# A change to a kernel

A Trainium2 kernel in raw Bass. Each change is traced through the code before it is run; then its result is given, and at the end why.

## The inputs

From the reference program:

~~~python
D_MODEL = 1024
BATCH = 1
SEQ = 1024
DEPTH = 1
EXPAND = 2
D_INNER = EXPAND * D_MODEL
D_CONV = D_INNER // 2
D_RET = D_INNER - D_CONV
RET_HEADS = 4
RET_QK_DIM = 256
RET_V_DIM = D_RET // RET_HEADS
CONV_WIDTH = 31
CHUNK = 128
ROPE_BASE = 10000.0
NORM_EPS = 1e-6
N_IN = 3 * D_CONV + 2 * RET_HEADS * RET_QK_DIM + 2 * D_RET
_first_inputs = first_inputs
_narrow_inputs = first_inputs
CHUNK_2 = 64
D_MIX = D_MODEL
HEAD_DIM = 64
GROUP_W = D_MIX // 4
A_GROUPS = GROUP_W // HEAD_DIM
A_BLOCK = 128
B_HEADS = GROUP_W // HEAD_DIM
B_PREV_CHUNKS = 8
B_BAND = (B_PREV_CHUNKS + 1) * CHUNK_2
REL_CLIP = 128
C_HEADS = GROUP_W // HEAD_DIM
IDX_HEADS = 8
IDX_DIM = 64
TOPK_MAX = 256
Q_BLOCK = 128
T5_BUCKETS = 32
T5_MAX_DIST = 128
N_MEM = 256
M_HEADS = GROUP_W // HEAD_DIM
DEEPNORM_ALPHA = (2 * DEPTH) ** 0.25
DEEPNORM_BETA = (8 * DEPTH) ** -0.25
LN_EPS = 1e-5
D_IN = sum(SPLITS)
_first_inputs_2 = second_inputs
_narrow_inputs_2 = second_inputs
CHUNK_3 = 64
D_FF = 2816
def setup_inputs(seed=0):
    out = dict(first_inputs(seed))
    for name, value in second_inputs(seed + 1).items():
        if name != "x":
            out[name + "_2"] = value
    for name, value in third_inputs(seed + 2).items():
        if name != "x":
            out[name + "_3"] = value
    return out
def setup_inputs(seed=0):
    import zlib
    import numpy as np
    out = dict(_drawn_inputs(seed))
    spreads = {}
    factors = {}
    for name, (base, spread) in spreads.items():
        noise = np.random.default_rng([zlib.crc32(name.encode()), seed]).standard_normal(out[name].shape)
        drawn = base * np.exp(spread * noise) if base else spread * noise
        out[name] = __import__('jax').numpy.asarray(drawn.astype(out[name].dtype))
    for name, factor in factors.items():
        out[name] = (out[name] * factor).astype(out[name].dtype)
    return out
~~~

## The kernel

This version passes the check below. Parts that the changes do not touch are left out, as marked.

~~~python
from contextlib import ExitStack
import numpy as np
import concourse.bass as bass
from concourse import mybir
F32 = mybir.dt.float32
F32R = mybir.dt.float32r
I32 = mybir.dt.int32
ACT = mybir.ActivationFunctionType
ALU = mybir.AluOpType
AXX = mybir.AxisListType.X
P = 128
S = 1024
D = 1024
KT = D // P
TT = S // P
HALF = 512
CONV_W = 31
PAD = CONV_W - 1
HEADS = 4
RET_DK = 256
NEG = -1.0e30
LOWEST = -3.0e38
TOPK = 256
BAND = 640
MEM = 256
D_FF = 2816
FT = D_FF // P
# ... lines 28 to 32 left out
COL = {}
# ... lines 34 to 42 left out
class Count:
    def __init__(self, eng, sem):
        self.eng, self.sem, self.n = eng, sem, 0
    def then(self, ins):
        self.n += 1
        ins.then_inc(self.sem, 1)
        self.eng.wait_ge(self.sem, self.n)
    def mark(self, ins):
        self.n += 1
        ins.then_inc(self.sem, 1)
    def settle(self):
        self.eng.wait_ge(self.sem, self.n)
def bcast(ap, offset, n, reps=P):
    return bass.AP(ap.tensor, offset, [[0, reps], [1, n]])
def build(nc, a, out):
    top = ExitStack()
    held = []
    def sem(name):
        held.append(nc.alloc_semaphore(name))
        return held[-1]
# ... lines 63 to 66 left out
    def at(kb, name, shape, dt=F32):
        size = 4 * int(np.prod(shape[1:]))
        assert kb * 1024 + size <= 206 * 1024, (name, kb, size)
        return nc.alloc_sbuf_tensor_at(name, shape, dt, offset=17 * 1024 + int(kb * 1024))
    with top:
        cols = at(0, "cols", [P, N_COLS])
        ident = at(2.5, "ident", [P, P])
# ... lines 74 to 79 left out
        pair = [top.enter_context(nc.psum_tensor(f"pair{i}", [P, 2, HALF], F32)) for i in range(4)]
# ... lines 81 to 83 left out
        def flat(pr):
            return pr[:, :, :].rearrange("p a b -> p (a b)")
# ... lines 86 to 117 left out
            def _(sp):
                sp.dma_start(cols[:], a["cols"]).then_inc(consts_in, 16)
                sp.dma_start(ident[:], a["ident"]).then_inc(consts_in, 16)
                sp.dma_start(adab[:], bcast(a["ada_b"], 0, 3 * D)).then_inc(consts_in, 16)
                for k in range(KT):
                    if k >= 3:
                        sp.wait_ge(ada_used, k - 2)
                    sp.dma_start(ada[:, k % 3, :], a["ada_w"][k * P:(k + 1) * P, :]).then_inc(ada_in[k % 3], 16)
                first_tiles(sp, a["w_conv"], 0, glu_w)
# ... lines 127 to 235 left out
        def products(bank, w, x, k, n_k, first=True, last=True):
# ... lines 237 to 491 left out
        rs = at(205.375, "rs", [P, 4, HEADS])
        qk_in = [sem(f"qk_in{s}") for s in range(2)]
        ret_in, gate_in, sc_mm, sc_ok = sem("ret_in"), sem("gate_in"), sem("sc_mm"), sem("sc_ok")
        kt_mm, kd_ok, o_mm, st_mm, st_ok = sem("kt_mm"), sem("kd_ok"), sem("o_mm"), sem("st_mm"), sem("st_ok")
        var_ok, rstd_ok, on_ok, ot_mm, ot_ok, gated = (sem("var_ok"), sem("rstd_ok"), sem("on_ok"), sem("ot_mm"),
                                                       sem("ot_ok"), sem("gated"))
# ... lines 498 to 520 left out
                def transposes(c):
                    pe.wait_ge(on_ok, HEADS * (c + 1))
                    if c:
                        pe.wait_ge(ot_ok, KT * c)
                    for j in range(KT):
                        last = nc.tensor.transpose(pair[0][:, j // 4, j % 4 * P:(j % 4 + 1) * P],
                                                   onorm[:, j // 2, j % 2 * P:(j % 2 + 1) * P], ident[:])
                    last.then_inc(ot_mm, 1)
# ... lines 529 to 628 left out
            def _(pool):
                for c in range(TT):
                    pool.wait_ge(ot_ok, KT * (c + 1))
                    pool.wait_ge(gate_in, 16 * (c + 1))
                    y = yrT[:, :, c * P:(c + 1) * P]
                    nc.gpsimd.tensor_tensor(y, y, gate_c[:], ALU.mult).then_inc(gated, 1)
# ... lines 635 to 648 left out
        with nc.Block() as block:
            @block.sync
            def _(sp):
                load_tiles(sp, a["conv_pw"], 2, KT - 2, pw_w, pw_split, 2)
            @block.gpsimd
            def _(pool):
                pool.sem_inc(pw_split, 2)
                split_tiles(pool, pw_parts, KT, pw_w, pw_hi, pw_split, pw_mm, 0)
# ... lines 657 to 680 left out
            def _(act):
# ... lines 682 to 688 left out
                for k in range(KT):
                    act.wait_ge(scaled_ok, k + 1)
                    nc.scalar.activation(cT[:, k, :], cT[:, k, :], ACT.Silu, bias=col("conv_ln_b", k),
                                         scale=col("conv_ln_g", k)).then_inc(act_ok, 1)
# ... lines 693 to 723 left out
        def project_out(tag, lhs, w_tile, w_order, w_loads, res_src, xt, tmp, small, g_bc, b_bc, g_src, b_src, dst,
                        hT=None, alpha=None, bias=None, first_norm=None,
                        prefetch=None, early=None):
# ... lines 727 to 730 left out
            norm_in, norm_sd, h_ok, tr_mm, tr_ok, h_out = (sem(tag + "_var"), sem(tag + "_sd"), sem(tag + "_h"),
                                                           sem(tag + "_tr"), sem(tag + "_trok"), sem(tag + "_hout"))
            own, rms_sq, lo_ok = sem(tag + "_dve"), sem(tag + "_sq"), sem(tag + "_lo")
# ... lines 734 to 759 left out
                    def transposes(t):
                        pe.wait_ge(h_ok, t + 1)
                        if t:
                            pe.wait_ge(lo_ok if parts else tr_ok, t)
                        for k in range(KT):
                            last = nc.tensor.transpose(pair[2][:, k // 4, k % 4 * P:(k % 4 + 1) * P],
                                                       xt[:, t % ring, k * P:(k + 1) * P], ident[:])
                        last.then_inc(tr_mm, 1)
# ... lines 768 to 856 left out
        h2 = nc.dram_tensor("h2", (S, D), F32, kind="Internal").ap()
# ... lines 858 to 864 left out
        project_out("out1", lambda k, t: (ycT if k < KT else yrT)[:, k % KT, t * P:(t + 1) * P],
                    lambda k: w_out_sb[:, k, :], range(2 * KT),
                    [(w_out_sb[:, k:k + 2, :], a["w_out"][:, k:k + 2, :], k) for k in range(0, 2 * KT, 2)], a["x"], xt1, tmp1, small1, lg_bc, lb_bc, a["ln_in_g"], a["ln_in_b"],
                    h2, hT=h2T, first_norm=(gate_bc, fg_bc, a["final_g"]),
                    prefetch=lambda sp: first_tiles(sp, a["w_ch2"], T2["iq"][0], ix_w))
# ... lines 870 to 872 left out
        vm = at(43, "vm", [P, 2, MEM])
# ... lines 874 to 877 left out
        chT = at(84, "chT", [P, 25, S])
# ... lines 879 to 884 left out
        SC_AT = {t: sum((u + 1) * P for u in range(2, t)) for t in range(2, TT)}
# ... lines 886 to 897 left out
        groups = [("a_u", 2, ACT.Gelu_apprx_tanh, 1.0), ("a_g", 2, ACT.Silu, 1.0), ("bq", 2, ACT.Identity, 0.125),
# ... lines 899 to 903 left out
        with nc.Block() as block:
            @block.sync
            def _(sp):
                load_tiles(sp, a["w_ch2"], chan("iq", 2), 2, ix_w, ix_mm, 2)
                sp.wait_ge(ix_mm, 5)
                sp.dma_start(wt[:, 0, :, :], a["w_ch2"][chan("ik"), :, :].rearrange("p (k c) -> p k c", k=KT))\
                    .then_inc(ix_w[0], 16)
                load_tiles(sp, a["w_ch2"], 0, 16, p2_w, p2_mm, 0)
                load_tiles(sp, a["w_ch2"], 20, 4, p2_w, p2_mm, 16)
            @block.gpsimd
            def _(pool):
                pool.dma_start(w_row[:], a["w_row2"][:, :, NR:N_R2]).then_inc(row_in, 16)
                pool.dma_start(b_row[:], a["b_row2"]).then_inc(row_in, 16)
                pool.dma_start(mem_sb[:], a["mem"].rearrange("(m p) d -> p m d", p=P)).then_inc(mem_in, 16)
                pool.dma_start(w_km[:], a["w_km"].rearrange("o p k -> p o k")).then_inc(mem_in, 16)
                pool.dma_start(w_vm[:], a["w_vm"]).then_inc(mem_in, 16)
                pool.wait_ge(row_mm, TT)
                pool.dma_start(w_row[:], a["w_row2"][:, :, 0:NR]).then_inc(row2_in, 16)
                pool.wait_ge(row2_in, 16)
            @block.tensor
            def _(pe):
# ... lines 925 to 939 left out
                pe.sem_inc(ix_mm, 2)
# ... lines 941 to 949 left out
                pe.sem_inc(p2_mm, 2)
# ... lines 951 to 986 left out
            def _(act):
                def row_evacuation(step, n):
                    for t in range(TT):
                        j = step * TT + t
                        act.wait_ge(row_mm, j + 1)
                        nc.scalar.activation(row2[:, t, n * NR:(n + 1) * NR], pair[2 + j % 4 // 2][:, j % 2, 0:NR],
                                             ACT.Copy).then_inc(row_ok, 1)
                act.sem_inc(ix_out, 2)
                act.wait_ge(bq_ok, 1)
                for i in range(5):
                    o = chan("iq", i) if i < 4 else chan("ik")
                    act.wait_ge(ix_mm, i + 3)
                    nc.scalar.activation(chT[:, o, :], flat(pair[i % 2]), ACT.Identity, bias=col("b_in_2", o),
                                         scale=0.125 if i < 4 else 1.0).then_inc(ix_out, 1)
                row_evacuation(0, 1)
                for n, (t, g) in enumerate(logits):
# ... lines 1003 to 1006 left out
                    nc.scalar.activation(relu[:, n % 2, 0:w], flat(pair[n % 4])[:, 0:w], ACT.Relu).then_inc(relu_ok, 1)
                row_evacuation(1, 0)
                for m in range(2):
                    act.wait_ge(memT_mm, m + 1)
                    nc.scalar.activation(memT[:, :, m * P:(m + 1) * P],
                                         flat(pair[m]).rearrange("p (k s) -> p k s", s=P), ACT.Copy).then_inc(memT_ok, 1)
                for i in range(4):
                    act.wait_ge(kv_mm, i + 1)
                    nc.scalar.activation((kmT if i < 2 else vm)[:, i % 2, :], pair[2 + i // 2][:, i % 2, 0:MEM],
                                         ACT.Copy).then_inc(kv_ok, 1)
                act.wait_ge(acc_ok, len(logits))
                act.sem_inc(p2_out, 2)
                n = 0
                for name, count, func, scale in groups:
                    for i in range(count):
                        o = chan(name, i)
                        act.wait_ge(p2_mm, n + 3)
                        nc.scalar.activation(chT[:, o, :], flat(pair[n % 2]), func, bias=col("b_in_2", o),
                                             scale=scale).then_inc(p2_out, 1)
                        n += 1
            @block.vector
            def _(dve):
# ... lines 1029 to 1035 left out
                for n, (t, g) in enumerate(logits):
                    w = (t + 1) * P
                    sc = choice[:, SC_AT[t]:SC_AT[t] + w]
# ... lines 1039 to 1042 left out
                    else:
                        dve.wait_ge(acc_ok, n)
                        nc.vector.scalar_tensor_tensor(sc, relu[:, n % 2, 0:w], iws[:, t, g:g + 1], sc, ALU.mult,
                                                       ALU.add).then_inc(acc_ok, 1)
# ... lines 1047 to 1052 left out
                for t in range(2, TT, 2):
                    pairs = [(topv[:, 8 * i:8 * i + 8], choice[:, SC_AT[t + i]:SC_AT[t + i] + (t + i + 1) * P])
                             for i in range(2)]
                    for n in range(TOPK // 8):
                        for best, sc in pairs:
                            if n:
                                dve.wait_ge(top_step, done - 1)
                            nc.vector.max(best, sc).then_inc(top_step, 1)
                            done += 1
                        for best, sc in pairs:
                            dve.wait_ge(top_step, done - 1)
                            nc.vector.match_replace(out=sc, in_to_replace=best, in_values=sc,
                                                    imm_value=LOWEST).then_inc(top_step, 1)
                            done += 1
                    for _, sc in pairs:
                        dve.wait_ge(top_step, done - 1)
                        nc.vector.tensor_scalar(sc, sc, LOWEST, NEG, ALU.is_gt, ALU.mult).then_inc(top_step, 1)
                        done += 1
        mixedT = at(52, "mixedT", [P, KT, S])
# ... lines 1072 to 1081 left out
        with nc.Block() as block:
            @block.sync
            def _(sp):
                sp.dma_start(wsT[:], a["a_wsT"]).then_inc(a_in, 16)
                sp.dma_start(a_g_bc[:], bcast(a["a_ln_g"], 0, MEM)).then_inc(a_in, 16)
                sp.dma_start(a_b_bc[:], bcast(a["a_ln_b"], 0, MEM)).then_inc(a_in, 16)
                sp.dma_start(a_row[:], a["a_bs"]).then_inc(a_in, 16)
            @block.scalar
            def _(act):
                nc.scalar.activation(row2[:, :, 0:MEM], row2[:, :, 0:MEM], ACT.Gelu_apprx_tanh).then_inc(a_gelu, 1)
                act.wait_ge(a_mv, 1)
                nc.scalar.activation(sda, mva[:, :, 1], ACT.Sqrt, bias=eps5[:]).then_inc(a_sd, 1)
            @block.vector
            def _(dve):
                chain = Count(dve, a_own)
# ... lines 1097 to 1099 left out
                for t in range(TT):
                    chain.mark(nc.vector.bn_stats(st6a[:, t, :], row2[:, t, 0:MEM]))
                chain.settle()
# ... lines 1103 to 1106 left out
                for t in range(TT):
                    chain.mark(nc.vector.scalar_tensor_tensor(row2[:, t, 0:MEM], row2[:, t, 0:MEM], mva[:, t, 0:1],
                                                              a_g_bc[:], ALU.subtract, ALU.mult))
                dve.wait_ge(a_sd, 1)
                chain.mark(nc.vector.reciprocal(rva, sda))
                chain.settle()
                for t in range(TT):
                    nc.vector.scalar_tensor_tensor(row2[:, t, 0:MEM], row2[:, t, 0:MEM], rva[:, t:t + 1], a_b_bc[:],
                                                   ALU.mult, ALU.add).then_inc(a_v_ok, 1)
                for c in range(2):
                    dve.wait_ge(a_mm, TT * (c + 1))
                    chain.then(nc.vector.tensor_tensor(mixedT[:, c, :], flat(pair[c]), chT[:, chan("a_u", c), :],
                                                       ALU.mult))
                    chain.then(nc.vector.tensor_tensor(mixedT[:, c, :], mixedT[:, c, :], chT[:, chan("a_g", c), :],
                                                       ALU.mult))
            @block.tensor
            def _(pe):
                pe.wait_ge(ws_ok, 1)
                for c in range(2):
                    for t in range(TT):
                        pe.wait_ge(a_v_ok, t + 1)
                        for i in range(2):
                            g = 2 * c + i
                            o = pair[c][64 * i:64 * i + 64, t // 4, t % 4 * P:(t % 4 + 1) * P]
                            nc.tensor.matmul(o, ones_row[:, 0:64], a_row[:, g * P:(g + 1) * P], start=True, stop=False)
# ... lines 1132 to 1303 stand in the diff
            return a["w_i3"][:, n, :]
# ... lines 1305 to 1312 stand in the diff
                    prefetch=lambda sp: load_rows(sp, w_i, 0, 2, p3_w, None), early=(wo2_early, 32))
        clear_semaphores(keep=p3_w)
        p3 = at(16, "p3", [P, 2 * KT, S])
        masks = at(80, "masks", [P, LEVELS + 1, P], I32)
        vi = at(116, "vi", [P, TT, HALF])
        p3_parts = (at(156.5, "p3_hi", [P, 2, KT, P], F32R), at(164.5, "p3_lo", [P, 2, KT, P], F32R))
        win = [at(148 + 4.125 * i, f"win{i}", [P, S + 16]) for i in range(2)]
        pool_inv = at(15, "pool_inv", [P, 4, 16])
        pool_w = at(13, "pool_w", [P, 4, P])
        lbs = at(4.25, "lbs", [P, 8, 4])
        p3_mm, p3_out, p3_hi, p3_split, i_mm, i_out = sem("p3_mm"), sem("p3_out"), sem("p3_hi_ok"), sem("p3_split"), sem("i_mm"), sem("i_out")
        c3_in, win_step, lb_dve, lb_act = sem("c3_in"), sem("win_step"), sem("lb_dve"), sem("lb_act")
        with nc.Block() as block:
            @block.sync
            def _(sp):
                load_rows(sp, w_i, 2, KT, p3_w, p3_split)
                load_tiles(sp, a["w_ch3"], 0, 2 * KT, p3_w, p3_split, KT)
            @block.gpsimd
            def _(pool):
                pool.dma_start(masks[:], a["levels"]).then_inc(c3_in, 16)
                pool.dma_start(pool_inv[:], a["pool_inv"]).then_inc(c3_in, 16)
                pool.dma_start(pool_w[:], a["pool_w"]).then_inc(c3_in, 16)
                pool.sem_inc(p3_split, 2)
                split_rows(pool, p3_parts, KT, p3_w, p3_hi, p3_split, p3_mm)
                split_tiles(pool, p3_parts, 2 * KT, p3_w, p3_hi, p3_split, p3_mm, KT)
                pool.wait_ge(c3_in, 48)
            @block.tensor
            def _(pe):
                pe.sem_inc(p3_mm, 2)
                multiply_rows(pe, p3_parts, h3T, KT, p3_split, p3_mm, i_mm, i_out)
                pe.wait_ge(i_out, 4)
                multiply_split(pe, p3_parts, h3T, 2 * KT, p3_split, p3_mm, p3_out, KT, 0)
            @block.scalar
            def _(act):
                act.sem_inc(p3_out, 2)
                for t in range(TT):
                    act.wait_ge(i_mm, t + 1)
                    nc.scalar.activation(vi[:, t, :], pair[t // 2][:, t % 2, :], ACT.Copy).then_inc(i_out, 1)
                act.wait_ge(lb_dve, 4)
                nc.scalar.activation(lbs[:, 1:3, :], lbs[:, 1:3, :], ACT.Exp).then_inc(lb_act, 1)
                for n, func in ((0, ACT.Copy), (1, ACT.Silu), (2, ACT.Sigmoid), (3, ACT.Silu)):
                    with act.Fori(0, 2) as i:
                        for s in range(2):
                            act.wait_ge(p3_mm, i * 2 + (KT + 4 * n + s + 3))
                            nc.scalar.activation(p3[:, bass.ds(i * 2 + (4 * n + s), 1), :], flat(pair[s]),
                                                 func).then_inc(p3_out, 1)
            @block.vector
            def _(dve):
                own = Count(dve, lb_dve)
                lb0, lb1 = col("hgrn_lb")[:, 0:4], col("hgrn_lb")[:, 4:8]
                own.then(nc.vector.tensor_tensor(lbs[:, 0, :], lb0, lb1, ALU.max))
                own.then(nc.vector.tensor_tensor(lbs[:, 1, :], lb0, lbs[:, 0, :], ALU.subtract))
                own.then(nc.vector.tensor_tensor(lbs[:, 2, :], lb1, lbs[:, 0, :], ALU.subtract))
                own.then(nc.vector.memset(win[0][:, 0:16], 0.0))
                own.then(nc.vector.memset(win[1][:, 0:16], 0.0))
                dve.wait_ge(lb_act, 1)
                own.then(nc.vector.tensor_tensor(lbs[:, 3, :], lbs[:, 1, :], lbs[:, 2, :], ALU.add))
                own.then(nc.vector.reciprocal(lbs[:, 4, :], lbs[:, 3, :]))
                own.then(nc.vector.tensor_tensor(lbs[:, 5, :], lbs[:, 1, :], lbs[:, 4, :], ALU.mult))
                own.then(nc.vector.tensor_scalar(lbs[:, 6, :], lbs[:, 5, :], -1.0, 1.0, ALU.mult, ALU.add))
                step = Count(dve, win_step)
                dve.wait_ge(c3_in, 48)
                for g, w in enumerate(POOL_WINDOWS):
# ... lines 1376 to 1379 left out
                    while m < w:
                        step.then(nc.vector.tensor_tensor(win[1 - i][:, 16:], win[i][:, 16:],
                                                          win[i][:, 16 - m:16 + S - m], ALU.add))
# ... lines 1383 to 1397 left out
        items = [(h, kind) for h in range(HEADS) for kind in kinds]
# ... lines 1399 to 1408 left out
        with nc.Block() as block:
# ... lines 1410 to 1425 left out
            def _(act):
                for h in range(HEADS):
                    f = p3[:, FT3 + h, :]
                    act.wait_ge(pre_dve, 3 + 2 * (h + 1))
                    nc.scalar.activation(f, f, ACT.Ln).then_inc(pre_act, 1)
                for g in range(4):
                    act.wait_ge(pool_mm, g + 1)
                    nc.scalar.activation(y3T[:, g, :], flat(pair[g]), ACT.Copy, scale=col("pool_scale", g)).then_inc(pool_ok, 1)
            @block.tensor
            def _(pe):
                for g in range(4):
                    for h in range(2):
                        last = nc.tensor.matmul(pair[g][:, h, :], pool_w[:, g, :], p3[:, g, h * HALF:(h + 1) * HALF],
                                                start=True, stop=True)
                    last.then_inc(pool_mm, 1)
        with nc.Block() as block:
            @block.vector
            def _(dve):
                def merge(n):
# ... lines 1445 to 1451 left out
                    m_ = masks[:, lev:lev + 1, :].broadcast_to([P, TT, P])
                    nc.vector.copy_predicated(score[:, h, :].rearrange("p (c s) -> p c s", s=P), m_,
                                              flat(pair[n % 4]).rearrange("p (c s) -> p c s", s=P)).then_inc(merged, 1)
# ... lines 1455 to 1482 left out
            def _(pool):
                for n, (h, kind) in enumerate(items):
                    if not has_diff(kind):
                        continue
                    pool.wait_ge(exp_ok, upto(n, has_exp))
                    if n >= 2 and upto(n - 2, has_mm):
                        pool.wait_ge(lv_mm, upto(n - 2, has_mm))
                    nc.gpsimd.tensor_tensor(ke[:, n % 2, :], kT3[:, h, :], dec_e[:, n % 2, :], ALU.mult).then_inc(ke_ok, 1)
            @block.scalar
            def _(act):
                def rows(n):
                    h, kind = items[n]
                    if kind == "end":
                        act.wait_ge(lv_mm, upto(n, has_mm))
                        nc.scalar.activation(kd_rows[:, h, :], flat(pair[n % 4]), ACT.Copy).then_inc(rows_ok, 1)
                for n in range(len(items) + 2):
                    if n < len(items):
                        h, kind = items[n]
                        e = dec_e[:, n % 2, :]
                        if has_diff(kind):
# ... lines 1503 to 1505 left out
                            nc.scalar.activation(e, e, ACT.Exp, scale=-1.0).then_inc(exp_ok, 1)
                        elif kind == "start":
# ... lines 1508 to 1510 left out
                            nc.scalar.activation(e, p3[:, FT3 + h, :], ACT.Exp).then_inc(exp_ok, 1)
# ... lines 1512 to 1514 left out
            def _(pe):
                for n, (h, kind) in enumerate(items):
# ... lines 1517 to 1519 left out
                    if n >= 4:
# ... lines 1521 to 1523 left out
                        elif was == "end":
                            pe.wait_ge(rows_ok, items[n - 4][0] + 1)
# ... lines 1526 to 1529 left out
                    for c in range(TT):
                        tok = slice(c * P, (c + 1) * P)
# ... lines 1532 to 1549 left out
        with nc.Block() as block:
            @block.sync
            def _(sp):
                for k in (4, 6):
                    sp.dma_start(w_o3[:, k:k + 2, :], a["w_out3"][:, k:k + 2, :]).then_inc(wo3_early, 16)
            @block.tensor
            def _(pe):
                def transposes(c):
                    pe.wait_ge(on3_ok, c + 1)
                    if c:
                        pe.wait_ge(y3_ok, c)
                    for h in range(HEADS):
                        last = nc.tensor.transpose(pair[2][:, 0, h * P:(h + 1) * P], on3[:, h, :], ident[:])
                    last.then_inc(ot3_mm, 1)
                for c in range(TT):
                    tok = slice(c * P, (c + 1) * P)
# ... lines 1566 to 1585 left out
            def _(act):
                b = p3[:, FT3:FT3 + HEADS, :].rearrange("p h (c s) -> p h c s", s=P)
                nc.scalar.activation(elast[:], b[:, :, :, P - 1], ACT.Exp).then_inc(el_ok, 1)
                for c in range(TT):
# ... lines 1590 to 1593 left out
                    for h in range(HEADS):
                        nc.scalar.activation(sq3[:, h, :], pair[0][:, c % 2, h * P:(h + 1) * P], ACT.Square,
                                             accum_out=ms3[:, h:h + 1]).then_inc(sq3_ok, 1)
# ... lines 1597 to 1599 left out
            def _(dve):
# ... lines 1601 to 1603 left out
                def gate(c):
                    dve.wait_ge(ot3_mm, c + 1)
                    tok = slice(c * P, (c + 1) * P)
# ... lines 1607 to 1632 left out
        project_out("out3", lambda k, t: y3T[:, k, t * P:(t + 1) * P], lambda k: w_o3[:, k, :],
# ... lines 1634 to 1637 left out
                    prefetch=lambda sp: first_tiles(sp, a["w_up"], 0, up_w), early=(wo3_early, 32))
# ... lines 1639 to 1644 left out
        with nc.Block() as block:
            @block.sync
            def _(sp):
                load_tiles(sp, a["w_up"], 2, 2 * FT - 2, up_w, up_split, 2)
                sp.wait_ge(up_split, 2 + 2 * FT)
                for n in range(2):
                    sp.dma_start(wt[:, n, :, :], a["w_down"][:, n, :].rearrange("p (k c) -> p k c", k=KT))\
                        .then_inc(dn_w[n], 16)
            @block.gpsimd
            def _(pool):
                pool.sem_inc(up_split, 2)
                split_tiles(pool, up_parts, 2 * FT, up_w, up_hi, up_split, up_mm, 0)
            @block.tensor
            def _(pe):
                pe.sem_inc(up_mm, 2)
                multiply_split(pe, up_parts, h4T, 2 * FT, up_split, up_mm, up_free, 0, 0, pairs=(0, 1, 2, 3))
            @block.scalar
            def _(act):
                w0, b0 = COL["conv_w_3"][0], COL["conv_b_3"][0]
                act.sem_inc(gelu_ok, 1)
                with act.Fori(0, FT // 2) as i:
                    for j in range(4):
                        act.wait_ge(up_mm, i * 4 + (j + 3))
                        act.wait_ge(g_ok, i * 2 + (j // 2 + 1))
                        nc.scalar.activation(ua[:, j, :], flat(pair[j]), ACT.Identity,
                                             bias=cols[:, bass.ds(i * 4 + (b0 + j), 1)],
                                             scale=cols[:, bass.ds(i * 4 + (w0 + 4 * FT + j), 1)]).then_inc(lin_ok, 1)
# ... lines 1672 to 1695 left out
        NG = TT // 2
# ... lines 1697 to 1709 left out
        with nc.Block() as block:
# ... lines 1711 to 1766 left out
            def _(pe):
                pe.sem_inc(dn_used, 2)
                def steps(g, i, first, last_):
                    for s in range(2):
                        pe.wait_ge(dn_lo_ok, i * 4 + (g * 2 * FT + 2 * s + 2))
                        for t in range(NG):
                            if g and first and s == 0:
                                pe.wait_ge(dn_res, t + 1)
                            for h in range(2):
                                tok = slice(t * P, (t + 1) * P)
# ... lines 1777 to 1846 left out
    mask = np.where(i[None, None, :] >= i[:, None, None], gamma[None, :, None] ** -(i[:, None, None] + 1.0), 0.0)
# ... lines 1848 to 1917 left out
~~~

## The check

Each version is built for the chip and then run in the instruction-level simulator with its race detector on. The run must end, and the outputs must be finite and agree with the reference within bounds. A version can fail by a data race, a semaphore race, a deadlock, NaN or inf, wrong values, a read of memory that it has not written, or a refusal by the build. The simulator fills memory that was never written with NaN and refuses most reads of bytes that still belong to an earlier tile.

## Change 1, to the kernel above

~~~diff
--- before.py
+++ after.py
@@ -1132,172 +1132,203 @@
                             last = nc.tensor.matmul(o, row2[:, t, g * 64:(g + 1) * 64], wsT[:, g, :], start=False,
                                                     stop=True)
                         last.then_inc(a_mm, 1)
-        def attention(tag, groups, s_ring, pt_ring, o_sb, small, loads, prefetch=None):
-            items = [(g, t, h) for g in groups for t in range(TT) for h in range(HEADS)]
-            n_items = len(items)
-            sc_mm, sc_max, own, ex_ok, tr_mm, pt_ok, pv_mm = (sem(tag + x) for x in (
-                "_sc", "_max", "_dve", "_exp", "_tr", "_pt", "_pv"))
-            o_ok, ot_mm, quad_ok, bias_in = (sem(tag + x) for x in ("_o", "_ot", "_quad", "_bias"))
-            nmax, sums, rsum, mx = small[:, 0:4], small[:, 4:12], small[:, 12:16], small[:, 16:20]
-            def at_end(n, lag):
-                m = n - lag
-                return (m - 3) // 4 if m >= 3 and m % 4 == 3 and m < n_items else None
-            with nc.Block() as block:
-                @block.sync
-                def _(sp):
-                    for to, src in loads[0]:
-                        sp.dma_start(to, src).then_inc(bias_in, 16)
-                    if prefetch:
-                        prefetch(sp)
-                @block.tensor
-                def _(pe):
-                    for n in range(n_items + 9):
-                        if n < n_items:
-                            g, t, h = items[n]
-                            first, tiles = g["span"](t)
-                            r = 64 * (h % 2)
-                            if n >= 2:
-                                pe.wait_ge(ex_ok, n - 1)
-                            for c0 in range(0, tiles * P, HALF):
-                                w = min(HALF, tiles * P - c0)
-                                last = nc.tensor.matmul(pair[n % 2][:, c0 // HALF, 0:w],
-                                                        chT[r:r + 64, g["q"] + h // 2, t * P:(t + 1) * P],
-                                                        g["keys"](h)[:, first * P + c0:first * P + c0 + w],
-                                                        start=True, stop=True)
-                            last.then_inc(sc_mm, 1)
-                        m = n - 2
-                        if 0 <= m < n_items:
-                            g, t, h = items[m]
-                            pe.wait_ge(ex_ok, m + 1)
-                            if m:
-                                pe.wait_ge(pt_ok, m)
-                            for k in range(g["span"](t)[1]):
-                                last = nc.tensor.transpose(pair[2][:, k // 4, k % 4 * P:(k % 4 + 1) * P],
-                                                           s_ring[:, m % 3, k * P:(k + 1) * P], ident[:])
-                            last.then_inc(tr_mm, 1)
-                        m = n - 3
-                        if 0 <= m < n_items:
-                            g, t, h = items[m]
-                            u = m // 4
-                            first, tiles = g["span"](t)
-                            pe.wait_ge(pt_ok, m + 1)
-                            if h == 0 and u >= 2:
-                                pe.wait_ge(quad_ok, u - 1)
-                            for k in range(tiles):
-                                last = nc.tensor.matmul(pair[3][:, u % 2, h * 64:(h + 1) * 64],
-                                                        pt_ring[:, m % 2, k * P:(k + 1) * P], g["v"](first + k, h),
-                                                        start=(k == 0), stop=(k == tiles - 1))
-                            last.then_inc(pv_mm, 1)
-                        u = at_end(n, 5)
-                        if u is not None:
-                            pe.wait_ge(o_ok, u + 1)
-                            for i in range(2):
-                                last = nc.tensor.transpose(pair[3][:, u % 2, (2 + i) * P:(3 + i) * P],
-                                                           o_sb[:, i * P:(i + 1) * P], ident[:])
-                            last.then_inc(ot_mm, 1)
-                @block.scalar
-                def _(act):
-                    for n in range(n_items + 2):
-                        if n < n_items:
-                            g, t, h = items[n]
-                            w = g["span"](t)[1] * P
-                            act.wait_ge(sc_max, n + 1)
-                            if n >= 3 and g["bias"] is None:
-                                act.wait_ge(tr_mm, n - 2)
-                            src = s_ring[:, n % 3, 0:w] if g["bias"] else flat(pair[n % 2])[:, 0:w]
-                            nc.scalar.activation(s_ring[:, n % 3, 0:w], src, ACT.Exp, bias=nmax[:, n % 4:n % 4 + 1],
-                                                 accum_out=sums[:, n % 8:n % 8 + 1]).then_inc(ex_ok, 1)
-                        m = n - 2
-                        if 0 <= m < n_items:
-                            w = items[m][0]["span"](items[m][1])[1] * P
-                            act.wait_ge(tr_mm, m + 1)
-                            if m >= 2:
-                                act.wait_ge(pv_mm, m - 1)
-                            nc.scalar.activation(pt_ring[:, m % 2, 0:w], flat(pair[2])[:, 0:w], ACT.Copy).then_inc(pt_ok, 1)
-                @block.vector
-                def _(dve):
-                    chain = Count(dve, own)
-                    dve.wait_ge(bias_in, 16 * len(loads[0]))
-                    for corner in loads[1]:
-                        chain.mark(nc.vector.memset(corner, NEG))
-                    chain.settle()
-                    for n in range(n_items + 9):
-                        if n < n_items:
-                            g, t, h = items[n]
-                            w = g["span"](t)[1] * P
-                            s_, p_, m_ = s_ring[:, n % 3, 0:w], flat(pair[n % 2])[:, 0:w], mx[:, n % 4:n % 4 + 1]
-                            dve.wait_ge(sc_mm, n + 1)
-                            if n >= 4:
-                                dve.wait_ge(ex_ok, n - 3)
-                            if g["bias"] is None:
-                                chain.then(nc.vector.reduce_max(m_, p_, AXX))
-                            else:
-                                if n >= 3:
-                                    dve.wait_ge(tr_mm, n - 2)
-                                bias, mask = g["bias"](h, t, w), g["mask"](t)
-                                a0, a1 = p_, bias
-                                if mask is not None:
-                                    chain.then(nc.vector.tensor_tensor(s_, p_, bias, ALU.add))
-                                    a0, a1 = s_, mask
-                                chain.then(nc.vector.tensor_tensor_reduce(out=s_, in0=a0, in1=a1, scale=1.0,
-                                                                          scalar=LOWEST, op0=ALU.add, op1=ALU.max,
-                                                                          accum_out=m_))
-                            nc.vector.tensor_scalar(nmax[:, n % 4:n % 4 + 1], m_, -1.0, None, ALU.mult).then_inc(sc_max, 1)
-                        u = at_end(n, 4)
-                        if u is not None:
-                            dve.wait_ge(pv_mm, 4 * (u + 1))
-                            chain.then(nc.vector.reciprocal(rsum, sums[:, u % 2 * 4:u % 2 * 4 + 4]))
-                            if u:
-                                dve.wait_ge(ot_mm, u)
-                            for h in range(HEADS):
-                                last = nc.vector.tensor_scalar(o_sb[:, h * 64:(h + 1) * 64],
-                                                               pair[3][:, u % 2, h * 64:(h + 1) * 64],
-                                                               rsum[:, h:h + 1], None, ALU.mult)
-                            last.then_inc(o_ok, 1)
-                        u = at_end(n, 6)
-                        if u is not None:
-                            g, t, _ = items[4 * u]
-                            dve.wait_ge(ot_mm, u + 1)
-                            tok = slice(t * P, (t + 1) * P)
-                            nc.vector.tensor_tensor(mixedT[:, g["out"]:g["out"] + 2, tok],
-                                                    pair[3][:, u % 2, 2 * P:4 * P].rearrange("p (c s) -> p c s", s=P),
-                                                    chT[:, g["gate"]:g["gate"] + 2, tok], ALU.mult).then_inc(quad_ok, 1)
-        s_x = at(84, "s_x", [P, 3, BAND])
-        pt_x = at(91.5, "pt_x", [P, 2, BAND])
-        o_x = at(96.5, "o_x", [P, 2 * P])
-        small_x = at(97.5, "small_x", [P, 32])
         bias_b = [at(200.75, "bias_b0", [P, 2, BAND]), at(45, "bias_b1", [P, 2, BAND])]
+        t5 = at(148, "t5", [P, HEADS, S])
+        w_o2 = at(116, "w_o2", [P, KT, D])
+        small_x = at(94, "small_x", [P, 32])
+        nmax, sums, mx = small_x[:, 0:4], small_x[:, 4:12], small_x[:, 12:16]
+        sums_rep = at(95, "sums_rep", [P, 2, 2, 64])
+        gated_rep = at(96, "gated_rep", [P, 2, P])
         def chan_keys(name):
             return lambda h: chT[64 * (h % 2):64 * (h % 2) + 64, chan(name, h // 2), :]
         def row_values(name):
             at0 = R2[name][0]
             return lambda kt, h: row2[:, kt, at0 + h * 64:at0 + (h + 1) * 64]
+        s_x, pt_x = at(84, "s_x", [P, 4, BAND]), at(5, "pt_x", [P, 4, BAND])
+        s_c, pt_c = at(100, "s_c", [P, 4, S]), at(164, "pt_c", [P, 4, S])
         group_m = {"q": chan("mq"), "gate": chan("mg"), "out": 6, "span": lambda t: (0, 2), "bias": None, "mask": None,
                    "keys": lambda h: kmT[64 * (h % 2):64 * (h % 2) + 64, h // 2, :],
-                   "v": lambda kt, h: vm[:, kt, h * 64:(h + 1) * 64]}
+                   "v": lambda kt, h: vm[:, kt, h * 64:(h + 1) * 64], "s": s_x, "pt": pt_x}
         group_b = {"q": chan("bq"), "gate": chan("bg"), "out": 2, "span": lambda t: (max(0, t - 4), min(t + 1, 5)),
                    "bias": lambda h, t, w: bias_b[h // 2][:, h % 2, BAND - w:BAND], "mask": lambda t: None,
-                   "keys": chan_keys("bk"), "v": row_values("bv")}
-        loads_b = [(b[:], a["bias_b"][:, 2 * i:2 * i + 2, :]) for i, b in enumerate(bias_b)]
-        corners_b = [b[0:64, :, BAND - 64:BAND] for b in bias_b] + [b[64:128, :, 0:64] for b in bias_b]
-        attention("mb", [group_m, group_b], s_x, pt_x, o_x, small_x, (loads_b, corners_b))
-        t5 = at(84, "t5", [P, HEADS, S])
-        s_c = at(100, "s_c", [P, 3, S])
-        pt_c = at(112, "pt_c", [P, 2, S])
-        o_c = at(164, "o_c", [P, 2 * P])
-        small_c = at(165, "small_c", [P, 32])
+                   "keys": chan_keys("bk"), "v": row_values("bv"), "s": s_x, "pt": pt_x}
         group_c = {"q": chan("cq"), "gate": chan("cg"), "out": 4, "span": lambda t: (0, t + 1),
                    "bias": lambda h, t, w: t5[:, h, S - w:S],
                    "mask": lambda t: choice[:, SC_AT[t]:SC_AT[t] + (t + 1) * P] if t >= 2 else None,
-                   "keys": chan_keys("ck"), "v": row_values("cv")}
-        w_o2 = at(120, "w_o2", [P, KT, D])
+                   "keys": chan_keys("ck"), "v": row_values("cv"), "s": s_c, "pt": pt_c}
+        items = [(g, t, p) for g in (group_m, group_b, group_c) for t in range(TT) for p in range(2)]
+        N_ITEMS, FIRST_C = len(items), 4 * TT
+        def width(n):
+            return items[n][0]["span"](items[n][1])[1] * P
+        units = []
+        last_unit = []
+        for n in range(N_ITEMS):
+            tiles = width(n) // P
+            for hh in range(2):
+                units += [(n, hh, k0, min(4, tiles - k0)) for k0 in range(0, tiles, 4)]
+            last_unit.append(len(units))
+        units_of = [[u for u in range(len(units)) if units[u][0] == n] for n in range(N_ITEMS)]
+        t_bank = [pair[2][:, 0, :], pair[2][:, 1, :], pair[3][:, 0, :]]
+        biased = [0]
+        for n in range(N_ITEMS):
+            biased.append(biased[-1] + (2 if items[n][0]["bias"] else 0))
+        at_bias, at_c, sc_mm, drained, maxed, sc_max, ex_ok = (sem("at_" + x) for x in (
+            "bias", "t5", "sc", "drained", "maxed", "max", "exp"))
+        tr_mm, pt_ok, pv_mm, rs_ok, rep_ok, mixed_ok, corner_ok = (sem("at_" + x) for x in (
+            "tr", "pt", "pv", "rs", "rep", "mixed", "corner"))
         wo2_early = sem("wo2_early")
-        def first_of_w_o2(sp):
-            for k in (0, KT - 1):
-                sp.dma_start(w_o2[:, k, :], a["w_out2"][:, k, :]).then_inc(wo2_early, 16)
-        attention("cc", [group_c], s_c, pt_c, o_c, small_c,
-                  ([(t5[:], a["bias_c"])],
-                   [t5[0:64, :, S - 64:S]]), prefetch=first_of_w_o2)
+        def o_slot(m):
+            return pair[3][:, 1, m % 2 * 256:m % 2 * 256 + P]
+        def rep_slot(m):
+            return pair[3][:, 1, m % 2 * 256 + P:m % 2 * 256 + 256]
+        with nc.Block() as block:
+            @block.sync
+            def _(sp):
+                for i, b in enumerate(bias_b):
+                    sp.dma_start(b[:], a["bias_b"][:, 2 * i:2 * i + 2, :]).then_inc(at_bias, 16)
+                sp.dma_start(t5[:], a["bias_c"]).then_inc(at_c, 16)
+                sp.wait_ge(mixed_ok, FIRST_C)
+                for k in range(2):
+                    sp.dma_start(w_o2[:, k, :], a["w_out2"][:, k, :]).then_inc(wo2_early, 16)
+            @block.tensor
+            def _(pe):
+                def scores(n):
+                    g, t, p = items[n]
+                    first, _ = g["span"](t)
+                    if n:
+                        if items[n - 1][0]["bias"]:
+                            pe.wait_ge(drained, biased[n])
+                        else:
+                            pe.wait_ge(ex_ok, 2 * n)
+                    for c0 in range(0, width(n), HALF):
+                        w = min(HALF, width(n) - c0)
+                        for hh in range(2):
+                            r = 64 * hh
+                            last = nc.tensor.matmul(pair[hh][:, c0 // HALF, 0:w],
+                                                    chT[r:r + 64, g["q"] + p, t * P:(t + 1) * P],
+                                                    g["keys"](2 * p + hh)[:, first * P + c0:first * P + c0 + w],
+                                                    start=True, stop=True)
+                            if c0 + w == width(n):
+                                last.then_inc(sc_mm, 1)
+                def transposes(n):
+                    for u in units_of[n]:
+                        _, hh, k0, count = units[u]
+                        pe.wait_ge(ex_ok, 2 * n + hh + 1)
+                        if u >= 3:
+                            pe.wait_ge(pt_ok, u - 2)
+                        for k in range(count):
+                            last = nc.tensor.transpose(t_bank[u % 3][:, k * P:(k + 1) * P],
+                                                       items[n][0]["s"][:, n % 2 * 2 + hh, (k0 + k) * P:(k0 + k + 1) * P],
+                                                       ident[:])
+                        last.then_inc(tr_mm, 1)
+                def values(n):
+                    g, t, p = items[n]
+                    first, tiles = g["span"](t)
+                    pe.wait_ge(pt_ok, last_unit[n])
+                    if n >= 2:
+                        pe.wait_ge(mixed_ok, n - 1)
+                    for k in range(tiles):
+                        for hh in range(2):
+                            last = nc.tensor.matmul(o_slot(n)[64 * hh:64 * hh + 64, :], g["v"](first + k, 2 * p + hh),
+                                                    g["pt"][:, n % 2 * 2 + hh, k * P:(k + 1) * P],
+                                                    start=(k == 0), stop=(k == tiles - 1))
+                    pe.wait_ge(rs_ok, n + 1)
+                    nc.tensor.transpose(rep_slot(n), sums_rep[:, n % 2, :, :].rearrange("p h d -> p (h d)"),
+                                        ident[:]).then_inc(pv_mm, 1)
+                pe.wait_ge(corner_ok, 1)
+                for n in range(N_ITEMS + 2):
+                    if n < N_ITEMS:
+                        scores(n)
+                    if 0 <= n - 1 < N_ITEMS:
+                        transposes(n - 1)
+                    if n >= 2:
+                        values(n - 2)
+            @block.scalar
+            def _(act):
+                def exponent(n, hh):
+                    g, t, p = items[n]
+                    s_ = g["s"][:, n % 2 * 2 + hh, 0:width(n)]
+                    act.wait_ge(sc_max, 2 * n + hh + 1)
+                    if g["bias"] is None and n >= 2:
+                        act.wait_ge(tr_mm, last_unit[n - 2])
+                    nc.scalar.activation(s_, s_ if g["bias"] else flat(pair[hh])[:, 0:width(n)], ACT.Exp,
+                                         bias=nmax[:, n % 2 * 2 + hh:n % 2 * 2 + hh + 1],
+                                         accum_out=sums[:, n % 4 * 2 + hh:n % 4 * 2 + hh + 1]).then_inc(ex_ok, 1)
+                def copies(n, hh):
+                    for u in units_of[n]:
+                        _, h_, k0, count = units[u]
+                        if h_ != hh:
+                            continue
+                        act.wait_ge(tr_mm, u + 1)
+                        if n >= 2:
+                            act.wait_ge(pv_mm, n - 1)
+                        nc.scalar.activation(items[n][0]["pt"][:, n % 2 * 2 + hh, k0 * P:(k0 + count) * P],
+                                             t_bank[u % 3][:, 0:count * P], ACT.Copy).then_inc(pt_ok, 1)
+                for n in range(N_ITEMS + 1):
+                    for hh in range(2):
+                        if n >= 1:
+                            copies(n - 1, hh)
+                        if n < N_ITEMS:
+                            exponent(n, hh)
+            @block.vector
+            def _(dve):
+                def maxima(n, hh):
+                    g, t, p = items[n]
+                    w, i = width(n), n % 2 * 2 + hh
+                    s_, p_, m_ = g["s"][:, i, 0:w], flat(pair[hh])[:, 0:w], mx[:, i:i + 1]
+                    dve.wait_ge(sc_mm, 2 * n + hh + 1)
+                    if n >= 2:
+                        dve.wait_ge(ex_ok, 2 * (n - 2) + hh + 1)
+                    if g["bias"] is None:
+                        nc.vector.reduce_max(m_, p_, AXX).then_inc(maxed, 1)
+                    else:
+                        if n >= 2:
+                            dve.wait_ge(tr_mm, last_unit[n - 2])
+                        bias, mask = g["bias"](2 * p + hh, t, w), g["mask"](t)
+                        if mask is None:
+                            nc.vector.tensor_tensor_reduce(out=s_, in0=p_, in1=bias, scale=1.0, scalar=LOWEST,
+                                                           op0=ALU.add, op1=ALU.max, accum_out=m_).then_inc(maxed, 1)
+                            dve.wait_ge(maxed, 2 * n + hh + 1)
+                            dve.sem_inc(drained, 1)
+                        else:
+                            nc.vector.tensor_tensor(s_, p_, bias, ALU.add).then_inc(drained, 1)
+                            dve.wait_ge(drained, biased[n] + hh + 1)
+                            nc.vector.tensor_tensor_reduce(out=s_, in0=s_, in1=mask, scale=1.0, scalar=LOWEST,
+                                                           op0=ALU.add, op1=ALU.max, accum_out=m_).then_inc(maxed, 1)
+                    dve.wait_ge(maxed, 2 * n + hh + 1)
+                    nc.vector.tensor_scalar(nmax[:, i:i + 1], m_, -1.0, None, ALU.mult).then_inc(sc_max, 1)
+                def reciprocals(n):
+                    dve.wait_ge(ex_ok, 2 * n + 2)
+                    if n >= 2:
+                        dve.wait_ge(pv_mm, n - 1)
+                    at0 = n % 4 * 2
+                    nc.vector.reciprocal(sums_rep[:, n % 2, :, :], sums[:, at0:at0 + 2].rearrange(
+                        "p (h o) -> p h o", o=1).broadcast_to([P, 2, 64])).then_inc(rs_ok, 1)
+                def mix(n):
+                    g, t, p = items[n]
+                    tok = slice(t * P, (t + 1) * P)
+                    dve.wait_ge(pv_mm, n + 1)
+                    nc.vector.tensor_tensor(gated_rep[:, n % 2, :], rep_slot(n), chT[:, g["gate"] + p, tok],
+                                            ALU.mult).then_inc(rep_ok, 1)
+                    dve.wait_ge(rep_ok, n + 1)
+                    nc.vector.tensor_tensor(mixedT[:, g["out"] + p, tok], o_slot(n), gated_rep[:, n % 2, :],
+                                            ALU.mult).then_inc(mixed_ok, 1)
+                dve.wait_ge(at_bias, 32)
+                for b in bias_b:
+                    nc.vector.memset(b[0:64, :, BAND - 64:BAND], NEG)
+                    nc.vector.memset(b[64:128, :, 0:64], NEG)
+                dve.wait_ge(at_c, 16)
+                nc.vector.memset(t5[0:64, :, S - 64:S], NEG).then_inc(corner_ok, 1)
+                dve.wait_ge(corner_ok, 1)
+                for n in range(N_ITEMS + 3):
+                    if n < N_ITEMS:
+                        maxima(n, 0)
+                    if 0 <= n - 1 < N_ITEMS:
+                        reciprocals(n - 1)
+                    if n < N_ITEMS:
+                        maxima(n, 1)
+                    if n >= 3:
+                        mix(n - 3)
         h3T = (at(84, "h3_hi", [P, KT, S], F32R), at(174, "h3_lo", [P, KT, S], F32R))
         p3_w = [sem(f"p3_w{s}") for s in range(2)]
         def w_i(n):
@@ -1305,8 +1336,8 @@
         h3 = nc.dram_tensor("h3", (S, D), F32, kind="Internal").ap()
         ALPHA = float(2.0 ** 0.25)
         project_out("out2", lambda k, t: mixedT[:, k, t * P:(t + 1) * P], lambda k: w_o2[:, k, :],
-                    [0, KT - 1] + list(range(1, KT - 1)),
-                    [(w_o2[:, k:k + 2, :], a["w_out2"][:, k:k + 2, :], k + 1) for k in range(1, KT - 1, 2)], h2,
+                    range(KT),
+                    [(w_o2[:, k:k + 2, :], a["w_out2"][:, k:k + 2, :], k) for k in range(2, KT, 2)], h2,
                     at(152, "xt2", [P, 2, D]), None, at(160, "small4", [P, 32]), at(161, "lg2", [P, D]),
                     at(165, "lb2", [P, D]), a["ln_g2"], a["ln_b2"], h3, hT=h3T, alpha=ALPHA,
                     bias=(at(169, "bo2", [P, D]), a["b_out2"]),
~~~

### Trace

1. Hunk one, first part: `attention` and its two calls (two blocks) go. One block now runs groups m, b and c. New tiles: s_x 84–94, small_x 94, sums_rep 95–96, gated_rep 96–97, s_c 100–116, w_o2 116–148 (was 120), t5 148–164 (was 84), pt_c 164–180, pt_x 5–15.
   Second part: PSUM. Scores go to pair[0] and pair[1], transposes to `t_bank` (pair[2] both banks, pair[3] bank 0), outputs and replicated reciprocals to pair[3] bank 1.
   Third part: new semaphores at_* and wo2_early; SP loads; PE, ACT and DVE loops of lag 2, 1 and 3.
   Hunk two: `project_out("out2", ...)` takes order range(KT) and pair loads for k = 2, 4, 6.

2. Items: 3 groups × 8 × 2 = 48, so `N_ITEMS` = 48 and `FIRST_C` = 32. Do the new tiles lie on live channels of chT (84–184, 4 KiB each)? a_u and a_g at 84–100 are last read in the block before. t5 lies on channels 16–19 and the old w_o2 already prefetched onto channel 16 during group c; iq is read only by the logits. The loads run 0–15 then 20–23 while `groups` begins a_u, a_g, bq, so bq is at 4–5. The order of the rest is in left-out lines; bk 6–7 and bg 8–9 fit the old placement of s_c, pt_c and w_o2[0] over 4–9. What lives at 5–15 under pt_x is also left out, and nothing is concluded from it.

3. Boundary b to c: maxima(32) writes s_c slots 0–1 over bq. It waits `sc_mm, 65`, incremented by a matmul of item 32, after all score matmuls of item 31 on TensorE; the Trainium skill's TensorE page says matmuls complete in program order, so bq reads are done. Slots 2–3, over channels 6–7, follow at item 33. w_o2[0:2] at 116–124 waits `mixed_ok, 32`, which is mix(31), the last use of a b gate. pt_c covers 20–23, whose reads by group m ended many items earlier. These close.

4. Second hunk: early loads are k = 0 and 1, 16 each, matching `early=(wo2_early, 32)`. The third tuple entry was k+1 for the pair at positions 2, 4, 6 of the old order; now it is k at positions 2, 4, 6. Same numbers. w_o2 ends at 148, below xt2 at 152.

5. Score counts. Width 640: c0 = 0 then 512; the hh = 0 and hh = 1 last pieces each increment `sc_mm`, two per item, as `2 * n + hh + 1` expects. The two heads use row tiles 0 and 64 but pair[0] and pair[1], so row tiles never share a bank. scores(16) waits `ex_ok, 32`; scores(17) waits `drained, 2`; scores(47) waits `drained, 62`, since 31 biased items precede it. For masked items `drained` comes from the tensor_tensor, otherwise from `dve.sem_inc` after the wait on maxed. Both stand on DVE in order. Closes.

6. Transposes: unit u takes t_bank[u % 3] and waits `pt_ok, u - 2`, so the ACT copy of unit u-3 has finished with that bank. Three separate banks, one reader each. ACT's copy for item n waits `pv_mm, n - 1`, so values(n-2) has read pt slot n%2. s slots wait `tr_mm, last_unit[n - 2]`. All ordered.

7. Deadlock? PE trip n: scores(n), transposes(n-1), values(n-2). ACT trip n: copies(n-1, 0), exponent(n, 0), copies(n-1, 1), exponent(n, 1). DVE trip n: maxima(n, 0), reciprocals(n-1), maxima(n, 1), mix(n-3). values(n-2) needs rs_ok from DVE trip n-1 and pt_ok from ACT trip n-1. DVE's reciprocals(n-1) needs `pv_mm, n - 2`, from values(n-3), PE trip n-1. mix(n-3) needs the same. At the end values(47) is PE trip 49 and mix(47) is DVE trip 50; both loops reach them. No cycle.

8. Values: is the arithmetic whole? sums_rep holds 1/sum per token, 64 copies per head; its transpose gives [64hh+d, token], the layout of o_slot. The gate `g["gate"] + p` matches. Each mix operation has one PSUM input and one SBUF input, legal on VectorE. The two open accumulation groups hh = 0 and 1 have disjoint quadrants, so `start` of one does not clear the other. Values are right if timing is.

9. pair[3] bank 1 next. `o_slot(m)` is columns m%2*256 to +128, `rep_slot(m)` the next 128. Both parities lie in this one 2 KiB bank: items even in columns 0–255, odd in 256–511. Bytes are double-buffered; the bank is not. The old code used `pair[3][:, u % 2, ...]`, a bank per parity. The question: can PE write item n's half while DVE reads item n-1's?

10. values(1), PE trip 3, waits `pt_ok, last_unit[1]` = 4 (group m: two units per item); n < 2, so no mixed_ok wait. mix(0), DVE trip 3, waits `pv_mm, 1` and comes after maxima(3, 1), which waits sc_mm = 8 from scores(3). After scores(3), PE goes on to transposes(2), waiting ex_ok 5 and 6 and pt_ok 2 and 3, then values(1). None of those comes from DVE trip 3. So mix(0), reading `rep_slot(0)` and `o_slot(0)` on all partitions, is unordered with values(1), writing `o_slot(1)` in the same bank and quadrants.

11. Does a later wait close it? Middle trip, values(20): `mixed_ok, 19` covers mix(18) only; mix(19) stands in DVE trip 22, beside values(20) in PE trip 22. `pt_ok` of item 20 comes from ACT trip 21, whose sc_max comes from DVE trip 21. `rs_ok, 21` comes from reciprocals(20), DVE trip 21, before mix(19), and guards only the transpose. transposes(21) waits ex_ok 44, from DVE trip 21 again. Nothing carries mix(19) to values(20). The last trip, values(47) against mix(46), is the same.

12. The PSUM page states that a TensorE write and a VectorE read of one bank × quadrant at once raise PSUM_COLLISION even at disjoint columns, and asks for semaphores by bank. The pairing recurs on all 47 neighbouring items, and both sides are released by the same scores(n), so overlap is likely.

13. Remaining places: sums slot n%4, written by exponent(n), was read by reciprocals(n-4), earlier in DVE order than sc_max of n. gated_rep is DVE only, and mix(n) waits `rep_ok, n + 1` between writing and reading its slot, which also covers the read in mix(n-1) before that slot is written again. corner_ok is incremented by the last memset before scores. These close.

14. Weighing: the arithmetic, counts and slots hold as printed; the hidden map at 5–15 KiB stays open. The one fault found is the shared bank, unordered from item 1 on. The forecast is a PSUM bank conflict between DVE's mix(n-1) and PE's values(n).

Verdict before the run: it fails with a data race (chance of passing: 23 in 100).

### Result

The version failed with a data race.

~~~text
PsumBankConflict: PSUM bank conflict (core 0): DVE READ(pair3) and the earlier PE WRITE(pair3) both use PSUM bank 7, partitions 0-31, and nothing orders them: the earlier instruction is PE instruction #4630 and engine DVE is only synchronized with PE instructions through #4621.
Prior Instruction I-9168 :  PE Matmult wait:S[at_rs]>=2 out=[dt.float32@pair3_set+896:[[1024, 128], [1, 128]]] in=[dt.float32@ident_50_set:[[128, 128], [1, 128]], dt.float32@sums_rep_9105_set+128:[[256, 128], [1, 128]]] start_tensor_calc=True stop_tensor_calc=True is_transpose=True tile_size=(128, 128) tile_position=(0, 0)  update:S[at_pv]++1
Current Instruction I-11053 : DVE TensorTensor wait:S[at_pv]>=1 out=[dt.float32@gated_rep_9106_set:[[256, 128], [1, 128]]] in=[dt.float32@pair3_set+640:[[1024, 128], [1, 128]], dt.float32@chT_7133_set+22528:[[25600, 128], [1, 128]]] op=AluOpType.mult  update:S[at_rep]++1
~~~

## Trying a fix

Steps 9 to 11 found this. The PE write at pair3+896 is values(1)'s transpose into `rep_slot(1)`; the DVE read at pair3+640 is mix(0) on `rep_slot(0)`, waiting only `at_pv` >= 1. Each parity needs its own bank, which `t_bank` must give up.

~~~diff
--- before.py
+++ after.py
@@ -1169,5 +1169,5 @@
             last_unit.append(len(units))
         units_of = [[u for u in range(len(units)) if units[u][0] == n] for n in range(N_ITEMS)]
-        t_bank = [pair[2][:, 0, :], pair[2][:, 1, :], pair[3][:, 0, :]]
+        t_bank = [pair[2][:, 0, :], pair[2][:, 1, :]]
         biased = [0]
         for n in range(N_ITEMS):
@@ -1179,7 +1179,7 @@
         wo2_early = sem("wo2_early")
         def o_slot(m):
-            return pair[3][:, 1, m % 2 * 256:m % 2 * 256 + P]
+            return pair[3][:, m % 2, 0:P]
         def rep_slot(m):
-            return pair[3][:, 1, m % 2 * 256 + P:m % 2 * 256 + 256]
+            return pair[3][:, m % 2, P:2 * P]
         with nc.Block() as block:
             @block.sync
@@ -1215,8 +1215,8 @@
                         _, hh, k0, count = units[u]
                         pe.wait_ge(ex_ok, 2 * n + hh + 1)
-                        if u >= 3:
-                            pe.wait_ge(pt_ok, u - 2)
+                        if u >= 2:
+                            pe.wait_ge(pt_ok, u - 1)
                         for k in range(count):
-                            last = nc.tensor.transpose(t_bank[u % 3][:, k * P:(k + 1) * P],
+                            last = nc.tensor.transpose(t_bank[u % 2][:, k * P:(k + 1) * P],
                                                        items[n][0]["s"][:, n % 2 * 2 + hh, (k0 + k) * P:(k0 + k + 1) * P],
                                                        ident[:])
@@ -1264,5 +1264,5 @@
                             act.wait_ge(pv_mm, n - 1)
                         nc.scalar.activation(items[n][0]["pt"][:, n % 2 * 2 + hh, k0 * P:(k0 + count) * P],
-                                             t_bank[u % 3][:, 0:count * P], ACT.Copy).then_inc(pt_ok, 1)
+                                             t_bank[u % 2][:, 0:count * P], ACT.Copy).then_inc(pt_ok, 1)
                 for n in range(N_ITEMS + 1):
                     for hh in range(2):
~~~

values(n) now shares a bank only with mix(n-2), which `mixed_ok, n - 1` already covers, and mix(n) waits for the last PE write of its bank. With two transpose banks, unit u waits for copy u-2. That copy belongs to the same item or the one before, and ACT reaches it without needing unit u, so no cycle arises. The hidden tiles under pt_x at 5 to 15 KiB and the left-out channel order remain the risk. Chance of passing: 82 in 100.

The patched version passed the check.

The run confirms that a bank per parity removes the reported conflict, and that the shorter transpose ring ends without deadlock; the patched version was not run on a chip. The patch cures the fault and keeps the merged block. It gives up the third transpose bank: TensorE now waits for the copy of unit u-2 instead of u-3. The doubt over pt_x and the channel order did not bear out in this check. The sentence "Each parity needs its own bank" is too strict. With both parities left in one bank, a `pe.wait_ge(mixed_ok, n)` before the writes of values(n), for n of 1 and more, would also order them after mix(n-1), and the third transpose bank could stay. By the printed waits it makes no cycle: mix(n-1) stands in the DVE trip beside values(n) and needs, directly or through ACT, only scores and transposes that PE has already issued and `pv_mm, n`, from values(n-1). That form was not run.

## Why change 1 failed

The deciding rule is the PSUM page's: two engines in one bank and quadrant need an order, whatever the columns.

Before the change, `pair[3][:, u % 2, ...]` gave each parity its own bank, and `pe.wait_ge(quad_ok, u - 1)` ordered its reuse after VectorE's last read there. The change also waits only for the use two back, now with `pe.wait_ge(mixed_ok, n - 1)`, but puts both parities in one bank.

A chip would be exposed too: the page gives PSUM_COLLISION and wrong reads when the accesses overlap; not run.

The trace in hindsight. The forecast was right. Steps 9 to 11 decided it.

Step 1 is false in "new semaphores at_* and wo2_early": `wo2_early = sem("wo2_early")` is an unchanged line. Step 12 is false in "both sides are released by the same scores(n)" for all 47 pairs: values(m+1) and mix(m) stand in trip m+3, and scores end at trip 47, so this holds for 45.

Step 2 rested on left-out lines for the channel order and 5–15 KiB. The failing run does not settle that doubt; the patched version, which keeps that placement, passed the check.

To carry over. When a change puts PSUM double buffers into column halves of one bank, check that the matmuls or transposes filling one half are ordered with the other engine's reads and writes of the other half in the same 32-partition quadrants: disjoint columns do not separate them. Either a bank for each buffer or a wait that covers the other half gives that order.
